# A change to a kernel

A Trainium2 kernel in raw Bass. Each change is traced through the code before it is run; then its result is given, and at the end why.

## The inputs

From the reference program:

~~~python
D_MODEL = 1024
BATCH = 1
SEQ = 2048
DEPTH = 1
D_MIX = D_MODEL
D_GLA = D_MIX // 2
D_CONV = D_MIX - D_GLA
GLA_HEADS = 4
GLA_DV = D_GLA // GLA_HEADS
GLA_DK = GLA_DV // 2
GLA_DQK = GLA_HEADS * GLA_DK
GLA_LOWRANK = 16
GATE_NORMALIZER = 16.0
CHUNK = 64
CONF_KERNEL = 31
CONF_GROUPS = 4
FFN_HIDDEN = 2816
FFN_KERNEL = 3
N_MOD = 6
EPS = 1e-6
SPLITS = (GLA_DQK, 2 * GLA_DQK, 2 * GLA_DQK + D_GLA, 2 * GLA_DQK + 2 * D_GLA,
          2 * GLA_DQK + 2 * D_GLA + GLA_LOWRANK)
IN_COLS = 2 * GLA_DQK + 2 * D_GLA + GLA_LOWRANK + 2 * D_CONV
kernel_name = "hymba_gla_conformer_convffn_adaln"
_drawn_inputs = setup_inputs
def setup_inputs(seed: int = 0) -> dict:
    key = jax.random.key(seed)
    ks = jax.random.split(key, 22)
    def nrm(k, shape, scale):
        return jax.random.normal(k, shape, jnp.float32) * scale
    F2 = 2 * FFN_HIDDEN
    return {
        "x": nrm(ks[0], (BATCH, SEQ, D_MODEL), 1.0),
        "c": nrm(ks[1], (BATCH, D_MODEL), 1.0),
        "ada_w": nrm(ks[2], (DEPTH, D_MODEL, N_MOD * D_MODEL), D_MODEL ** -0.5),
        "ada_b": nrm(ks[3], (DEPTH, N_MOD * D_MODEL), 0.02),
        "norm1_g": 1.0 + nrm(ks[4], (DEPTH, D_MODEL), 0.02),
        "w_in": nrm(ks[5], (DEPTH, D_MODEL, IN_COLS), D_MODEL ** -0.5),
        "w_alpha": nrm(ks[6], (DEPTH, GLA_LOWRANK, GLA_DQK), GLA_LOWRANK ** -0.5),
        "b_alpha": nrm(ks[7], (DEPTH, GLA_DQK), 0.1),
        "gla_norm_g": 1.0 + nrm(ks[8], (DEPTH, GLA_DV), 0.02),
        "conf_dw_w": nrm(ks[9], (DEPTH, CONF_KERNEL, D_CONV), CONF_KERNEL ** -0.5),
        "conf_dw_b": nrm(ks[10], (DEPTH, D_CONV), 0.02),
        "conf_gn_g": 1.0 + nrm(ks[11], (DEPTH, D_CONV), 0.02),
        "conf_gn_b": nrm(ks[12], (DEPTH, D_CONV), 0.02),
        "conf_pw_w": nrm(ks[13], (DEPTH, D_CONV, D_CONV), D_CONV ** -0.5),
        "conf_pw_b": nrm(ks[14], (DEPTH, D_CONV), 0.02),
        "w_out": nrm(ks[15], (DEPTH, D_MIX, D_MODEL), D_MIX ** -0.5),
        "norm2_g": 1.0 + nrm(ks[16], (DEPTH, D_MODEL), 0.02),
        "w_up": nrm(ks[17], (DEPTH, D_MODEL, F2), D_MODEL ** -0.5),
        "ffn_dw_w": nrm(ks[18], (DEPTH, FFN_KERNEL, F2), FFN_KERNEL ** -0.5),
        "ffn_dw_b": nrm(ks[19], (DEPTH, F2), 0.02),
        "w_down": nrm(ks[20], (DEPTH, FFN_HIDDEN, D_MODEL), FFN_HIDDEN ** -0.5),
        "final_g": 1.0 + nrm(ks[21], (D_MODEL,), 0.02),
    }
def setup_inputs(seed=0):
    import zlib
    import numpy as np
    out = dict(_drawn_inputs(seed))
    spreads = {}
    factors = {'norm1_g': 3.88,
     'gla_norm_g': 7.395,
     'conf_dw_b': 27.143,
     'conf_gn_g': 64.0,
     'conf_gn_b': 64.0,
     'conf_pw_b': 57.264,
     'norm2_g': 13.232,
     'ffn_dw_b': 14.087,
     'final_g': 7.694}
    for name, (base, spread) in spreads.items():
        noise = np.random.default_rng([zlib.crc32(name.encode()), seed]).standard_normal(out[name].shape)
        drawn = base * np.exp(spread * noise) if base else spread * noise
        out[name] = __import__('jax').numpy.asarray(drawn.astype(out[name].dtype))
    for name, factor in factors.items():
        out[name] = (out[name] * factor).astype(out[name].dtype)
    return out
~~~

## The kernel

This version passes the check below. Parts that the changes do not touch are left out, as marked.

~~~python
from contextlib import ExitStack
import concourse.bass as bass
from concourse import mybir
F32 = mybir.dt.float32
F32R = mybir.dt.float32r
U8 = mybir.dt.uint8
ALU = mybir.AluOpType
ACT = mybir.ActivationFunctionType
P = 128
SEQ, D = 2048, 1024
KD = D // P
HALF = 1024
NHALF = SEQ // HALF
TT = HALF // P
NB = HALF // 512
CHUNK = 64
NCH = HALF // CHUNK
HEADS, DK, DV = 4, 64, 128
LOWRANK = 16
D_GLA = D_CONV = 512
TAPS = 31
HALO = TAPS - 1
FH = 2816
HT = FH // P
NG = HT // 2
FTAPS = 3
EPS = 1e-6
GATE = 16.0
COL_Q, COL_K, COL_V, COL_G = 0, 256, 512, 1024
COL_A = 1536
COL_UVAL = COL_A + LOWRANK
COL_UGATE = COL_UVAL + D_CONV
S_A = 0
S_U = 1
S_QK = 9
S_V = 13
S_G = 17
S_PW = 21
S_OUT = 25
S_FFN = 33
NSLAB = S_FFN + 3 * HT
PER = dict(
# ... lines 43 to 45 left out
    x_in=64, x_again=64, fg_in=16, out_stored=16 * TT,
# ... lines 47 to 55 left out
    u_in=2 * HT, conv_half=2 * HT, conv_ready=2 * HT, silu_ready=HT, s_prod=HT, s_hi=HT, s_lo=HT,
    down_done=NG * TT, down_added=NG * TT, final_done=TT,
)
CREDIT = dict(split_done=2, slab_done=2, h_lo=1, conv_ready=4, down_done=8, down_added=1, y_added=1, y_tr=1,
              pwout_lo=1)
def build(nc, x, c, ada_w, ada_b, norm1_g, w_in, w_alpha, b_alpha, gla_norm_g, conf_dw_w, conf_dw_b,
          conf_gn_g, conf_gn_b, conf_pw_w, conf_pw_b, w_out, norm2_g, w_up, ffn_dw_w, ffn_dw_b, w_down,
          final_g, out):
    with ExitStack() as ctx:
        def sb(name, shape, dt=F32):
            return ctx.enter_context(nc.sbuf_tensor(name, shape, dt))
        sem = {n: ctx.enter_context(nc.semaphore(n)) for n in PER}
        once = {n: ctx.enter_context(nc.semaphore(n)) for n in (
            "vec_in", "ident_zero", "ident_ready", "mask_one", "mask_tri", "mask_ready", "ones_set", "center_ready",
            "consts_set", "vec_tr", "vec_ready", "c_silu", "mod_done", "mod_ready", "scale_ready", "alpha_in",
            "ada_in0", "ada_in1")}
        def at(name, h, k, passed=0):
            const = h * PER[name] + k + CREDIT.get(name, 0)
            return sem[name], passed + const if const else passed
        arena_at = -(-nc.sbuf_base // 32) * 32
        arena = sb("arena", [P, 15650])
        act_hi = sb("act_hi", [P, KD, HALF], F32R)
        act_lo = sb("act_lo", [P, KD, HALF], F32R)
        resid = sb("resid", [P, TT, D])
# ... lines 80 to 82 left out
        tmp = sb("tmp", [P, 2048])
        ident = sb("ident", [P, P])
        ones = sb("ones", [P, P])
        center = sb("center", [P, P])
        mask = sb("mask", [P, 2 * P], U8)
        vecs = sb("vecs", [P, 127])
        cw = sb("cw", [P, 4 * TAPS])
        fw = sb("fw", [P, FTAPS * 2 * HT])
        mod = sb("mod", [P, 6 * KD])
        scale1 = sb("scale1", [P, KD])
        scale2 = sb("scale2", [P, KD])
        alpha = sb("alpha", [LOWRANK, 256])
        c_col = sb("c_col", [P, KD])
# ... lines 96 to 100 left out
        c_act = sb("c_act", [P, KD])
        def view(at_, n):
            return arena[:, at_:at_ + n]
# ... lines 104 to 106 left out
        q_st = view(6144, 4096).rearrange("p (a t) -> p a t", a=4)
        USLOT = HALO + HALF
        conv_buf = [view(10240 + i * USLOT, USLOT) for i in range(5)]
# ... lines 110 to 116 left out
        UB = 1026
# ... lines 118 to 131 left out
        ps = [ctx.enter_context(nc.psum_tensor(f"ps{i}", [P, 1024], F32)) for i in range(4)]
        block = ctx.enter_context(nc.Block())
        V_G1, V_G2, V_ADAB, V_GLAG, V_BA, V_CB, V_GG, V_GB, V_PB, V_FB = 0, 8, 16, 64, 65, 67, 71, 75, 79, 83
        def rows(ap, p=P):
            return ap.rearrange("o (a p) -> (o a) p", p=p)
        w_in2, w_out2, w_up2, pw2 = w_in[0], w_out[0], w_up[0], conf_pw_w[0]
        w_down2, ada2 = w_down[0], ada_w[0]
        def slab_src(s):
            if s >= S_OUT:
                w, col = w_out2, (s - S_OUT) * P
            elif s >= S_PW:
                w, col = pw2, (s - S_PW) * P
            elif s >= S_QK:
                w, col = w_in2, (s - S_QK) * P
            elif s >= S_U:
                i = (s - S_U) // 2
                w, col = w_in2, (COL_UVAL if (s - S_U) % 2 else COL_UGATE) + i * P
            else:
                w, col = w_in2, COL_A
            return w.rearrange("(k p) n -> p k n", p=P)[:, :, col:col + P]
        def vec_rows(n):
            return tmp[:, n * P:(n + 1) * P]
        def ada_buf(n):
            return arena[:, n * 4096:(n + 1) * 4096].rearrange("p (k n) -> p k n", k=KD)
        @block.sync
        def _(sp):
            sp.dma_start(vec_rows(0)[0:8, :], rows(norm1_g)).then_inc(once["vec_in"], 16)
            sp.dma_start(vec_rows(0)[8:16, :], rows(norm2_g)).then_inc(once["vec_in"], 16)
            sp.dma_start(vec_rows(0)[16:64, :], rows(ada_b)).then_inc(once["vec_in"], 16)
            sp.dma_start(vec_rows(0)[64:65, :], gla_norm_g).then_inc(once["vec_in"], 16)
            sp.dma_start(vec_rows(0)[65:67, :], rows(b_alpha)).then_inc(once["vec_in"], 16)
            for n, v in enumerate((conf_dw_b, conf_gn_g, conf_gn_b, conf_pw_b)):
                sp.dma_start(vec_rows(0)[67 + 4 * n:71 + 4 * n, :], rows(v)).then_inc(once["vec_in"], 16)
            sp.dma_start(vec_rows(0)[83:127, :], rows(ffn_dw_b)).then_inc(once["vec_in"], 16)
            sp.dma_start(vec_rows(1)[0:124, :], conf_dw_w[0].rearrange("k (a p) -> (k a) p", p=P)).then_inc(once["vec_in"], 16)
            ffn_rows = ffn_dw_w[0].rearrange("k (a p) -> (k a) p", p=P)
            sp.dma_start(vec_rows(2)[0:88, :], ffn_rows[0:88, :]).then_inc(once["vec_in"], 16)
            sp.dma_start(vec_rows(3)[0:44, :], ffn_rows[88:132, :]).then_inc(once["vec_in"], 16)
            sp.dma_start(c_col[:, :], c.rearrange("o (p k) -> (o p) k", p=P)).then_inc(once["vec_in"], 16)
            sp.dma_start(alpha[:, :], w_alpha[0]).then_inc(once["alpha_in"], 16)
            ada_v = ada2.rearrange("(p k) n -> p k n", p=P)
            for n in range(12):
                if n >= 2:
                    sp.wait_ge(once["mod_done"], n - 1)
                sp.dma_start(ada_buf(n % 2), ada_v[:, :, n * 512:(n + 1) * 512]).then_inc(once[f"ada_in{n % 2}"], 16)
            def load(h, s, slot, src, k=0, n=1024):
                sp.wait_ge(*at("split_done", h, s - 2, k))
                dst = raw[slot][:, 0:n]
                if len(src.shape) == 3:
                    dst = dst.rearrange("p (k n) -> p k n", n=P)
                sp.dma_start(dst, src).then_inc(sem[f"raw_in{slot}"], 16)
            up_v = w_up2.rearrange("(k p) n -> p k n", p=P)
            for h in range(NHALF):
                for s in range(S_FFN):
                    load(h, s, s % 3, slab_src(s), n=512 if S_PW <= s < S_OUT else 1024)
                def up(g, s, k):
                    for i in range(4):
                        col = g * 256 + (FH if i % 2 else 0) + (i // 2) * P
                        load(h, s + i, (s + i) % 3, up_v[:, :, bass.ds(col, P)], k)
                def down(g, s, k):
                    for i in range(2):
                        load(h, s + i, (s + i) % 3, w_down2[bass.ds(g * 256 + i * P, P), :], k)
                up(0, S_FFN, 0)
                with sp.Fori(0, NG // 2) as gg:
                    for b in range(2):
                        up(gg * 2 + (b + 1), S_FFN + 4 + 6 * b, gg * 12)
                        down(gg * 2 + b, S_FFN + 8 + 6 * b, gg * 12)
                down(NG - 1, NSLAB - 2, 0)
        @block.gpsimd
        def _(pool):
            pool.sem_inc(sem["split_done"], CREDIT["split_done"])
            nc.gpsimd.memset(ident[:, :], 0.0).then_inc(once["ident_zero"], 1)
            pool.wait_ge(once["ident_zero"], 1)
            nc.gpsimd.affine_select(out=ident[:, :], in_=ident[:, :], compare_op=ALU.not_equal, fill=1.0, base=0,
                                    pattern=[[-1, P]], channel_multiplier=1).then_inc(once["ident_ready"], 1)
            mask_f = tmp[:, 512:768].rearrange("p (a i) -> p a i", a=2)
            nc.gpsimd.memset(mask_f, 1.0).then_inc(once["mask_one"], 1)
            pool.wait_ge(once["mask_one"], 1)
            nc.gpsimd.affine_select(out=mask_f, in_=mask_f, compare_op=ALU.is_ge, fill=0.0, base=0,
                                    pattern=[[0, 2], [1, P]], channel_multiplier=-1).then_inc(once["mask_tri"], 1)
            pool.wait_ge(once["mask_tri"], 1)
            nc.gpsimd.memset(mask_f[0:CHUNK, :, CHUNK:P], 0.0).then_inc(once["mask_tri"], 1)
            pool.wait_ge(once["mask_tri"], 2)
            nc.gpsimd.tensor_copy(mask[:, :], tmp[:, 512:768]).then_inc(once["mask_ready"], 1)
            def split(h, s, k, kr, n=1024, down=None, downs=0):
                slot = s % 3
                pool.wait_ge(*at(f"raw_in{slot}", h, 16 * (s // 3 + 1), kr * 16))
                r = raw[slot][:, 0:n]
                if down is not None:
                    nc.gpsimd.tensor_tensor(r, r, gt2_row, ALU.mult).then_inc(sem["down_scaled"], 1)
                    pool.wait_ge(*at("down_scaled", h, down + 1, downs))
                pool.wait_ge(*at("slab_done", h, s - 2, k))
                pool.sem_inc(sem["slot_taken"], 1)
                nc.gpsimd.tensor_scalar(w_hi[slot][:, 0:n], r, 1.0, 0.0, ALU.mult, ALU.add).then_inc(sem["split_hi"], 1)
                pool.wait_ge(*at("split_hi", h, s + 1, k))
                nc.gpsimd.tensor_tensor(w_lo[slot][:, 0:n], r, w_hi[slot][:, 0:n].bitcast(F32), ALU.subtract)\
                    .then_inc(sem["split_done"], 1)
            for h in range(NHALF):
                with pool.Fori(0, S_PW // 3) as j:
                    for i in range(3):
                        split(h, i, j * 3, j)
                for s in range(S_PW, S_FFN):
                    split(h, s, 0, 0, n=512 if s < S_OUT else 1024)
                for s in range(S_FFN, S_FFN + 4):
                    split(h, s, 0, 0)
                pool.wait_ge(*at("gt2_ready", h, 1))
                with pool.Fori(0, NG // 2) as gg:
                    for b in range(2):
                        s0 = S_FFN + 4 + 6 * b
                        for i in range(4):
                            split(h, s0 + i, gg * 12, gg * 4)
                        for i in range(4, 6):
                            split(h, s0 + i, gg * 12, gg * 4, down=2 * b + i - 4, downs=gg * 4)
                for i in range(2):
                    split(h, NSLAB - 2 + i, 0, 0, down=HT - 2 + i)
        def pf(s):
            return f"pfree{s % 2}", s // 2
        @block.tensor
        def _(pe):
            for n in ("slab_done", "y_tr", "down_done"):
                pe.sem_inc(sem[n], CREDIT[n])
            mm = nc.tensor.matmul
            pe.wait_ge(once["vec_in"], 14 * 16)
            pe.wait_ge(once["ident_ready"], 1)
            for n, r in enumerate((127, 124, 88, 44)):
                last = nc.tensor.transpose(ps[3][:, n * P:n * P + r], vec_rows(n)[0:r, :], ident[0:r, 0:r])
            last.then_inc(once["vec_tr"], 1)
            pe.wait_ge(once["c_silu"], 1)
            for n in range(12):
                pe.wait_ge(once[f"ada_in{n % 2}"], 16 * (n // 2 + 1))
                for m in range(4):
                    for k in range(KD):
                        last = mm(ps[2][:, 4 * n + m:4 * n + m + 1], ada_buf(n % 2)[:, k, m * P:(m + 1) * P],
                                  c_act[:, k:k + 1], start=(k == 0), stop=(k == KD - 1))
                last.then_inc(once["mod_done"], 1)
            def norm_transposes(h, w):
                for j in range(16):
                    blk, k = j // 8, j % 8
                    if k == 0:
                        pe.wait_ge(*at("xh_ready", h, w * TT + 4 * blk + 4))
                    if j >= 4:
                        pe.wait_ge(*at("hs_ready", h, w * 16 + j - 3))
                    dst = ps[2 + j % 4 // 2][:, j % 2 * 512:j % 2 * 512 + 512]
                    for t in range(4):
                        last = nc.tensor.transpose(dst[:, t * P:(t + 1) * P],
                                                   xhat[:, 4 * blk + t, k * P:(k + 1) * P], ident[:, :])
                    last.then_inc(sem["norm_tr"], 1)
            def project(dst, slot, K):
                wh = w_hi[slot][:, :].rearrange("p (k n) -> p k n", n=P)
                wl = w_lo[slot][:, :].rearrange("p (k n) -> p k n", n=P)
                for nb in range(NB):
                    cols = slice(nb * 512, nb * 512 + 512)
                    for k in range(K):
                        mm(dst[:, cols], wh[:, k, :], act_hi[:, k, cols], start=(k == 0), stop=False)
                        mm(dst[:, cols], wh[:, k, :], act_lo[:, k, cols], start=False, stop=False)
                        last = mm(dst[:, cols], wl[:, k, :], act_hi[:, k, cols], start=False, stop=(k == K - 1))
                last.then_inc(sem["slab_done"], 1)
            def slab(h, s):
                pe.wait_ge(*at("split_done", h, s + 1))
                pe.wait_ge(*at(pf(s)[0], h, pf(s)[1]))
                project(ps[s % 2], s % 3, 4 if S_PW <= s < S_OUT else KD)
            def turn(src, dst, done):
                for t in range(TT):
                    last = nc.tensor.transpose(dst[:, t * P:(t + 1) * P], src[:, t * P:(t + 1) * P], ident[:, :])
                last.then_inc(sem[done], 1)
            def turn_v(h, i):
                pe.wait_ge(*at(pf(S_V + i)[0], h, pf(S_V + i)[1] + 1))
                if i < 2:
                    pe.wait_ge(*at("z_read", h, 1))
                else:
                    pe.wait_ge(*at("v_ready", h, i - 1))
                turn(t_buf[i % 2], ps[2 + i % 2], "v_tr")
            def turn_y(h, m):
                pe.wait_ge(*at(pf(S_OUT + m)[0], h, pf(S_OUT + m)[1] + 1))
                pe.wait_ge(*at("y_added", h, m - 1))
                turn(t_buf[m % 2], ps[2 + m % 2], "y_tr")
            def scores(h, tt):
# ... lines 309 to 321 left out
            def keys_values(h, tt):
                pe.wait_ge(*at("sckt_read", h, tt + 1))
                if tt:
                    pe.wait_ge(*at("state_ready", h, 2 * tt))
                for par in range(2):
                    t = slice(64 * par, 64 * par + 64)
                    for head in range(HEADS):
                        hp, hd = head // 2, head % 2
                        last = mm(ps[3][64 * hd:64 * hd + 64, par * 512 + hp * P:par * 512 + hp * P + P],
                                  k_out[t, hp, tt * P + 64 * hd:tt * P + 64 * hd + 64], v_tok[t, tt, head * DV:(head + 1) * DV],
                                  start=True, stop=True)
                last.then_inc(sem["kv_done"], 1)
# ... lines 334 to 346 left out
            def up(h, s, k, ht, b):
                for i in range(2):
                    pe.wait_ge(*at("split_done", h, s + i + 1, k))
                    pe.wait_ge(*at("pfree0" if i else "pfree1", h, (17 if i else 16) + b, ht))
                    project(ps[0 if i else 1], (s + i) % 3, KD)
# ... lines 352 to 366 left out
                                last.then_inc(sem["slab_done"], 1)
                    last.then_inc(sem["down_done"], 1)
                pe.wait_ge(*at("down_done", h, g0 * TT + TT, g * TT))
                pe.sem_inc(sem["slab_done"], 1)
            for h in range(NHALF):
# ... lines 372 to 382 left out
                last.then_inc(sem["z_done"], 1)
                for s in range(S_U + 1, S_PW):
                    slab(h, s)
                    if S_V < s <= S_V + 4:
                        turn_v(h, s - S_V - 1)
                pe.wait_ge(*at("qk_in", h, 4))
                pe.wait_ge(*at("v_ready", h, 4))
# ... lines 390 to 445 left out
        @block.scalar
        def _(act):
            A = nc.scalar.activation
            act.wait_ge(once["vec_in"], 14 * 16)
            A(c_act[:, :], c_col[:, :], ACT.Silu).then_inc(once["c_silu"], 1)
            act.wait_ge(once["vec_tr"], 1)
            A(vecs[:, :], ps[3][:, 0:127], ACT.Copy)
            A(cw[:, :], ps[3][:, P:P + 124], ACT.Copy)
            A(fw[:, 0:88], ps[3][:, 2 * P:2 * P + 88], ACT.Copy)
            A(fw[:, 88:132], ps[3][:, 3 * P:3 * P + 44], ACT.Copy).then_inc(once["vec_ready"], 1)
            act.wait_ge(once["vec_ready"], 1)
            act.wait_ge(once["scale_ready"], 1)
            def rstd(h, w, src, k):
                act.wait_ge(*at(src, h, k))
                for t in range(TT):
                    if t:
                        act.wait_ge(*at("sumsq", h, w * TT + t))
                    A(junk, resid[:, t, :], ACT.Square, accum_out=stat[:, t:t + 1]).then_inc(sem["sumsq"], 1)
                act.wait_ge(*at("sumsq", h, w * TT + TT))
                A(stat[:, TT:2 * TT], stat[:, 0:TT], ACT.Ln, bias=eps_col[:, 0:1], scale=1.0 / D).then_inc(sem["ln_done"], 1)
                act.wait_ge(*at("ln_done", h, w + 1))
                A(stat[:, TT:2 * TT], stat[:, TT:2 * TT], ACT.Exp, scale=-0.5).then_inc(sem["rstd_ready"], 1)
            def modulate(h, w, scale, shift):
                for j in range(16):
                    k = j % 8
                    act.wait_ge(*at("norm_tr", h, w * 16 + j + 1))
                    act.wait_ge(*at("h_lo", h, w * 16 + j - 1))
                    A(hs[j % 2], ps[2 + j % 4 // 2][:, j % 2 * 512:j % 2 * 512 + 512], ACT.Identity,
                      scale=scale[:, k:k + 1], bias=mod[:, shift + k:shift + k + 1]).then_inc(sem["hs_ready"], 1)
            def free(s, ins):
                ins.then_inc(sem[pf(s)[0]], 1)
            def sigmoid(h, i):
                s = S_U + 2 * i
                act.wait_ge(*at("slab_done", h, s + 1))
                if i >= 2:
                    act.wait_ge(*at("u_split", h, 2 * i - 3))
                free(s, A(t_buf[i % 2], ps[s % 2][:, :], ACT.Sigmoid))
            for h in range(NHALF):
                act.wait_ge(*at("out_stored", h, 0))
                x_t = x[0].rearrange("(a p) d -> p a d", p=P)
                for n in range(4):
                    act.dma_start(resid[:, 2 * n:2 * n + 2, :], x_t[:, h * TT + 2 * n:h * TT + 2 * n + 2, :]).then_inc(sem["x_in"], 16)
                rstd(h, 0, "x_in", 64)
                modulate(h, 0, scale1, 0)
                act.wait_ge(*at("z_done", h, 1))
                for a in range(2):
                    b = vecs[:, V_BA + a:V_BA + a + 1]
                    A(q_in[:, a, :], ps[2 + a][:, :], ACT.Abs, bias=b)
                    ins = A(k_in[:, a, :], ps[2 + a][:, :], ACT.Identity, bias=b)
                ins.then_inc(sem["z_read"], 1)
                act.wait_ge(*at("z_read", h, 1))
                A(q_in, q_in, ACT.Exp, scale=-1.0).then_inc(sem["z_exp"], 1)
                act.wait_ge(*at("z_exp", h, 1))
# ... lines 499 to 513 left out
                def v_ready(i):
                    act.wait_ge(*at("v_tr", h, i + 1))
                    A(v_tok[:, :, i * DV:(i + 1) * DV], ps[2 + i % 2][:, :].rearrange("p (t c) -> p t c", t=TT),
                      ACT.Copy).then_inc(sem["v_ready"], 1)
# ... lines 518 to 556 left out
                for i in range(4):
                    act.wait_ge(*at("gn_done", h, i + 1))
                    A(conv_buf[i][:, 0:HALF], conv_buf[i][:, 0:HALF], ACT.Silu, scale=vecs[:, V_GG + i:V_GG + i + 1],
                      bias=vecs[:, V_GB + i:V_GB + i + 1]).then_inc(sem["gn_silu"], 1)
                for i in range(4):
                    s = S_PW + i
                    act.wait_ge(*at("slab_done", h, s + 1))
                    act.wait_ge(*at("pwout_lo", h, i - 1))
                    free(s, A(t_buf[i % 2], ps[s % 2][:, :], ACT.Identity, bias=vecs[:, V_PB + i:V_PB + i + 1]))
                act.wait_ge(*at("o_lo", h, 4))
                for n in range(4):
                    act.dma_start(resid[:, 2 * n:2 * n + 2, :], x_t[:, h * TT + 2 * n:h * TT + 2 * n + 2, :])\
                        .then_inc(sem["x_again"], 16)
                act.wait_ge(*at("pwout_lo", h, 4))
                for m in range(KD):
                    s = S_OUT + m
                    act.wait_ge(*at("slab_done", h, s + 1))
                    act.wait_ge(*at("y_tr", h, m - 1))
                    free(s, A(t_buf[m % 2], ps[s % 2][:, :], ACT.Copy, scale=mod[:, 16 + m:17 + m]))
                act.wait_ge(*at("y_tr", h, 8))
                rstd(h, 1, "y_added", 8)
                modulate(h, 1, scale2, 24)
# ... lines 579 to 607 left out
                    act.dma_start(out_t[:, h * TT + t:h * TT + t + 1, :], resid[:, t:t + 1, :]).then_inc(sem["out_stored"], 16)
            act.wait_ge(sem["out_stored"], NHALF * PER["out_stored"])
        @block.vector
        def _(dve):
            V = nc.vector
# ... lines 613 to 617 left out
            V.memset(ffn_halo[:, :, :], 0.0)
            V.memset(eps_col[:, :], EPS).then_inc(once["consts_set"], 1)
            dve.wait_ge(once["ident_ready"], 1)
            dve.wait_ge(once["ones_set"], 1)
            V.tensor_tensor(center[:, :], ident[:, :], ones[:, :], ALU.subtract).then_inc(once["center_ready"], 1)
            dve.wait_ge(once["vec_ready"], 1)
            dve.wait_ge(once["mod_done"], 12)
            V.tensor_tensor(mod[:, :], ps[2][:, 0:6 * KD], vecs[:, V_ADAB:V_ADAB + 6 * KD], ALU.add)\
                .then_inc(once["mod_ready"], 1)
            dve.wait_ge(once["mod_ready"], 1)
            V.scalar_tensor_tensor(scale1[:, :], mod[:, 8:16], 1.0, vecs[:, V_G1:V_G1 + 8], ALU.add, ALU.mult)
            V.scalar_tensor_tensor(scale2[:, :], mod[:, 32:40], 1.0, vecs[:, V_G2:V_G2 + 8], ALU.add, ALU.mult)\
                .then_inc(once["scale_ready"], 1)
            dve.wait_ge(once["mask_ready"], 1)
            def normed(h, w):
                dve.wait_ge(*at("rstd_ready", h, w + 1))
                for t in range(TT):
                    V.tensor_scalar(xhat[:, t, :], resid[:, t, :], stat[:, TT + t:TT + t + 1], None, ALU.mult)\
                        .then_inc(sem["xh_ready"], 1)
            def split(h, hi, lo, src, name, n, passed=0):
                V.tensor_copy(hi, src).then_inc(sem[name + "_hi"], 1)
                dve.wait_ge(*at(name + "_hi", h, n, passed))
                V.tensor_tensor(lo, src, hi.bitcast(F32), ALU.subtract).then_inc(sem[name + "_lo"], 1)
            def split_norm(h, w):
                for j in range(16):
                    blk, k = j // 8, j % 8
                    cols = slice(blk * 512, blk * 512 + 512)
                    dve.wait_ge(*at("hs_ready", h, w * 16 + j + 1))
                    split(h, act_hi[:, k, cols], act_lo[:, k, cols], hs[j % 2], "h", w * 16 + j + 1)
            for h in range(NHALF):
                dve.wait_ge(*at("slab_done", h, 0))
                normed(h, 0)
                split_norm(h, 0)
                V.memset(scanmask, 1.0).then_inc(sem["mask_set"], 1)
                dve.wait_ge(*at("mask_set", h, 1))
                V.memset(scanmask[:, 0:HALF:CHUNK], 0.0).then_inc(sem["mask_set"], 1)
                dve.wait_ge(*at("slab_done", h, S_A + 1))
                V.tensor_copy(a_lr[0:LOWRANK, :], ps[0][0:LOWRANK, :]).then_inc(sem["pfree0"], 1)
                dve.wait_ge(*at("mask_set", h, 2))
                dve.wait_ge(*at("zl_ready", h, 1))
                V.scalar_tensor_tensor(k_in, k_in, 0.0, q_in, ALU.min, ALU.subtract).then_inc(sem["log_decay"], 1)
                dve.wait_ge(*at("log_decay", h, 1))
                for a in range(2):
                    ins = V.tensor_tensor_scan(cum[:, a, :], scanmask, k_in[:, a, :], 0.0, ALU.mult, ALU.add)
                ins.then_inc(sem["cum_ready"], 1)
                dve.wait_ge(*at("cum_ready", h, 1))
                cum_c = cum.rearrange("p a (c t) -> p (a c) t", t=CHUNK)
                out_c = k_out.rearrange("p a (c t) -> p (a c) t", t=CHUNK)
                shape = [P, 2 * NCH, CHUNK]
                V.tensor_tensor(out_c, cum_c, cum_c[:, :, CHUNK // 2 - 1:CHUNK // 2].to_broadcast(shape), ALU.subtract)\
                    .then_inc(sem["ref_ready"], 1)
                V.memset(q_st[64:128, 0, :], 0.0)
                V.memset(q_st[64:128, 2, :], 0.0)
                V.memset(q_st[0:64, 1, :], 0.0)
                V.memset(q_st[0:64, 3, :], 0.0)
                dve.wait_ge(*at("ref_exp", h, 1))
                V.tensor_tensor(out_c, cum_c[:, :, CHUNK - 1:CHUNK].to_broadcast(shape), cum_c, ALU.subtract)\
                    .then_inc(sem["last_ready"], 1)
                def glu(i):
                    s = S_U + 2 * i + 1
                    buf = conv_buf[i + 1]
                    V.tensor_copy(buf[:, 0:HALO], conv_halo[:, i, :])
                    dve.wait_ge(*at("slab_done", h, s + 1))
                    dve.wait_ge(*at(pf(s - 1)[0], h, pf(s - 1)[1] + 1))
                    V.tensor_tensor(buf[:, HALO:HALO + HALF], ps[s % 2][:, :], t_buf[i % 2], ALU.mult)\
                        .then_inc(sem["u_split"], 1)
                    dve.wait_ge(*at("u_split", h, 2 * i + 1))
                    dve.sem_inc(sem[pf(s)[0]], 1)
                    V.tensor_copy(conv_halo[:, i, :], buf[:, HALF:HALF + HALO]).then_inc(sem["u_split"], 1)
                def taps(i, first, last):
                    dst = conv_buf[i][:, 0:HALF]
                    for k in range(first, last):
                        src = conv_buf[i + 1][:, k:k + HALF]
                        w = cw[:, 4 * k + i:4 * k + i + 1]
                        if k == 0:
                            dve.wait_ge(*at("u_split", h, 2 * i + 2))
                            ins = V.tensor_scalar(dst, src, w, vecs[:, V_CB + i:V_CB + i + 1], ALU.mult, ALU.add)
                        else:
                            ins = V.scalar_tensor_tensor(dst, src, w, dst, ALU.mult, ALU.add)
                        ins.then_inc(sem["conv_tap"], 1)
                        dve.wait_ge(*at("conv_tap", h, TAPS * i + k + 1))
                def queries(a):
                    s = S_QK + a
                    dve.wait_ge(*at("slab_done", h, s + 1))
                    q = ps[s % 2]
                    V.scalar_tensor_tensor(q_in[:, a, :], q[:, :], DK ** -0.5, q_in[:, a, :], ALU.mult, ALU.mult)
                    for hd in range(2):
                        d = slice(64 * hd, 64 * hd + 64)
                        ins = V.scalar_tensor_tensor(q_st[d, 2 * a + hd, :], q[d, :], DK ** -0.5, cum[d, a, :],
                                                     ALU.mult, ALU.mult)
                    ins.then_inc(sem["qk_in"], 1)
                    dve.wait_ge(*at("qk_in", h, a + 1))
                    dve.sem_inc(sem[pf(s)[0]], 1)
                def keys(a):
                    s = S_QK + 2 + a
                    dve.wait_ge(*at("slab_done", h, s + 1))
                    V.tensor_tensor(k_in[:, a, :], ps[s % 2][:, :], k_in[:, a, :], ALU.mult)
                    V.tensor_tensor(k_out[:, a, :], ps[s % 2][:, :], k_out[:, a, :], ALU.mult).then_inc(sem["qk_in"], 1)
                    dve.wait_ge(*at("qk_in", h, a + 3))
                    dve.sem_inc(sem[pf(s)[0]], 1)
                glu(0)
                taps(0, 0, 15)
                glu(1)
                taps(0, 15, TAPS)
                glu(2)
                taps(1, 0, 15)
                glu(3)
                dve.wait_ge(*at("exps_ready", h, 1))
                taps(1, 15, 22)
                queries(0)
                taps(1, 22, 28)
                queries(1)
                taps(1, 28, TAPS)
                taps(2, 0, 4)
                keys(0)
                taps(2, 4, 11)
                keys(1)
                taps(2, 11, TAPS)
                taps(3, 0, TAPS)
                def read_scores(tt):
                    dve.wait_ge(*at("o_done", h, tt - 1) if tt else at("v_tr", h, 4))
                    dve.wait_ge(*at("sckt_done", h, tt + 1))
                    for hd in range(2):
                        V.copy_predicated(sc_sb[tt % 2][:, hd].rearrange("p a i -> p (a i)"), mask[:, :],
                                          ps[2][:, hd * 512:hd * 512 + 2 * P])
                    V.tensor_copy(k_out[:, :, tt * P:(tt + 1) * P], ps[2][:, 2 * P:4 * P].rearrange("p (a d) -> p a d", a=2)).then_inc(sem["sckt_read"], 1)
# ... lines 744 to 793 left out
                        .then_inc(sem["y_added"], 1)
# ... lines 795 to 802 left out
                def add_down(g, g0, first=0, last=TT):
                    for tt in range(first, last):
                        dve.wait_ge(*at("down_done", h, g0 * TT + tt + 1, g * TT))
                        V.tensor_tensor(resid[:, tt, :], ps[2 + tt % 2][:, :], resid[:, tt, :], ALU.add)\
                            .then_inc(sem["down_added"], 1)
# ... lines 808 to 816 left out
                                               ALU.mult, ALU.add).then_inc(sem["conv_ready"], 1)
# ... lines 818 to 843 left out
_INS = ["x", "c", "ada_w", "ada_b", "norm1_g", "w_in", "w_alpha", "b_alpha", "gla_norm_g", "conf_dw_w", "conf_dw_b",
        "conf_gn_g", "conf_gn_b", "conf_pw_w", "conf_pw_b", "w_out", "norm2_g", "w_up", "ffn_dw_w", "ffn_dw_b",
        "w_down", "final_g"]
def kernel(**inputs):
# ... lines 848 to 853 left out
    for name in _INS:
        a = _np.ascontiguousarray(inputs[name])
        arrays[f"in_{name}_dram"] = a
        args.append(nc.dram_tensor(f"in_{name}_dram", a.shape, _mybir.dt.from_np(a.dtype), kind="ExternalInput").ap())
    args.append(nc.dram_tensor("out_0_dram", (1, SEQ, D), F32, kind="ExternalOutput").ap())
# ... lines 859 to 862 left out
~~~

## The check

Each version is built for the chip and then run in the instruction-level simulator with its race detector on. The run must end, and the outputs must be finite and agree with the reference within bounds. A version can fail by a data race, a semaphore race, a deadlock, NaN or inf, wrong values, a read of memory that it has not written, or a refusal by the build. The simulator fills memory that was never written with NaN and refuses most reads of bytes that still belong to an earlier tile. The race detector takes semaphore waits and drains, with what follows from them, as order. Queue order serves between TensorE's matmuls and transposes, except in the row-tile case below; on another engine it does not order a compute instruction's write after an earlier compute instruction's read, whatever the distance. It also counts as data races, when nothing orders them, two engines on one PSUM bank and 32-partition quadrant, reads included; two matmuls from different row tiles of one tiling mode into one bank and quadrant; and two Pool instructions in which different Q7 cores both read or both write the same 16 partitions, the cores being counted from each operand's start partition. A wait on an engine's compute instruction covers its earlier compute instructions. Most reads of SBUF or PSUM bytes last written under another tensor's name are refused, padding included.

## Change 1, to the kernel above

~~~diff
--- before.py
+++ after.py
@@ -56,7 +56,7 @@
     u_in=2 * HT, conv_half=2 * HT, conv_ready=2 * HT, silu_ready=HT, s_prod=HT, s_hi=HT, s_lo=HT,
     down_done=NG * TT, down_added=NG * TT, final_done=TT,
 )
-CREDIT = dict(split_done=2, slab_done=2, h_lo=1, conv_ready=4, down_done=8, down_added=1, y_added=1, y_tr=1,
+CREDIT = dict(split_done=2, slab_done=3, h_lo=1, conv_ready=4, down_done=8, down_added=1, y_added=1, y_tr=1,
               pwout_lo=1)
 def build(nc, x, c, ada_w, ada_b, norm1_g, w_in, w_alpha, b_alpha, gla_norm_g, conf_dw_w, conf_dw_b,
           conf_gn_g, conf_gn_b, conf_pw_w, conf_pw_b, w_out, norm2_g, w_up, ffn_dw_w, ffn_dw_b, w_down,
@@ -67,8 +67,8 @@
         sem = {n: ctx.enter_context(nc.semaphore(n)) for n in PER}
         once = {n: ctx.enter_context(nc.semaphore(n)) for n in (
             "vec_in", "ident_zero", "ident_ready", "mask_one", "mask_tri", "mask_ready", "ones_set", "center_ready",
-            "consts_set", "vec_tr", "vec_ready", "c_silu", "mod_done", "mod_ready", "scale_ready", "alpha_in",
-            "ada_in0", "ada_in1")}
+            "consts_set", "vec_tr", "vec_ready", "c_in", "c_silu", "mod_acc", "mod_sum", "mod_ready", "scale_ready",
+            "alpha_in", "ada_in0", "ada_in1", "ada_in2")}
         def at(name, h, k, passed=0):
             const = h * PER[name] + k + CREDIT.get(name, 0)
             return sem[name], passed + const if const else passed
@@ -151,10 +151,33 @@
             return w.rearrange("(k p) n -> p k n", p=P)[:, :, col:col + P]
         def vec_rows(n):
             return tmp[:, n * P:(n + 1) * P]
+        ADA_N = 256
+        ADA_1, ADA_ALL = 2 * D // ADA_N, 6 * D // ADA_N
         def ada_buf(n):
-            return arena[:, n * 4096:(n + 1) * 4096].rearrange("p (k n) -> p k n", k=KD)
+            if n < ADA_1:
+                buf = view(8192 + n % 3 * 2048, 2048)
+            else:
+                t = (0, 2, 6)[n % 3]
+                buf = resid[:, t:t + 2, :].rearrange("p a b -> p (a b)")
+            return buf.rearrange("p (k n) -> p k n", k=KD)
+        def acc_buf(n):
+            if n < ADA_1:
+                at_ = 14336 + n % 4 * ADA_N
+            else:
+                at_ = (7168, 9216)[n % 8 // 4] + n % 4 * ADA_N
+            return view(at_, ADA_N)
         @block.sync
         def _(sp):
+            sp.dma_start(c_col[:, :], c.rearrange("o (p k) -> (o p) k", p=P)).then_inc(once["c_in"], 16)
+            ada_v = ada2.rearrange("(p k) n -> p k n", p=P)
+            def load_ada(n):
+                if n == ADA_1:
+                    sp.wait_ge(*at("xh_ready", 0, TT))
+                if n >= 3 and not ADA_1 <= n < ADA_1 + 3:
+                    sp.wait_ge(once["mod_acc"], KD * (n - 2))
+                sp.dma_start(ada_buf(n), ada_v[:, :, n * ADA_N:(n + 1) * ADA_N]).then_inc(once[f"ada_in{n % 3}"], 16)
+            for n in range(3):
+                load_ada(n)
             sp.dma_start(vec_rows(0)[0:8, :], rows(norm1_g)).then_inc(once["vec_in"], 16)
             sp.dma_start(vec_rows(0)[8:16, :], rows(norm2_g)).then_inc(once["vec_in"], 16)
             sp.dma_start(vec_rows(0)[16:64, :], rows(ada_b)).then_inc(once["vec_in"], 16)
@@ -167,13 +190,9 @@
             ffn_rows = ffn_dw_w[0].rearrange("k (a p) -> (k a) p", p=P)
             sp.dma_start(vec_rows(2)[0:88, :], ffn_rows[0:88, :]).then_inc(once["vec_in"], 16)
             sp.dma_start(vec_rows(3)[0:44, :], ffn_rows[88:132, :]).then_inc(once["vec_in"], 16)
-            sp.dma_start(c_col[:, :], c.rearrange("o (p k) -> (o p) k", p=P)).then_inc(once["vec_in"], 16)
             sp.dma_start(alpha[:, :], w_alpha[0]).then_inc(once["alpha_in"], 16)
-            ada_v = ada2.rearrange("(p k) n -> p k n", p=P)
-            for n in range(12):
-                if n >= 2:
-                    sp.wait_ge(once["mod_done"], n - 1)
-                sp.dma_start(ada_buf(n % 2), ada_v[:, :, n * 512:(n + 1) * 512]).then_inc(once[f"ada_in{n % 2}"], 16)
+            for n in range(3, ADA_1):
+                load_ada(n)
             def load(h, s, slot, src, k=0, n=1024):
                 sp.wait_ge(*at("split_done", h, s - 2, k))
                 dst = raw[slot][:, 0:n]
@@ -184,6 +203,9 @@
             for h in range(NHALF):
                 for s in range(S_FFN):
                     load(h, s, s % 3, slab_src(s), n=512 if S_PW <= s < S_OUT else 1024)
+                    if h == 0 and 2 <= s < 10:
+                        for i in range(2):
+                            load_ada(ADA_1 + 2 * (s - 2) + i)
                 def up(g, s, k):
                     for i in range(4):
                         col = g * 256 + (FH if i % 2 else 0) + (i // 2) * P
@@ -251,19 +273,20 @@
             for n in ("slab_done", "y_tr", "down_done"):
                 pe.sem_inc(sem[n], CREDIT[n])
             mm = nc.tensor.matmul
-            pe.wait_ge(once["vec_in"], 14 * 16)
+            pe.wait_ge(once["vec_in"], 13 * 16)
             pe.wait_ge(once["ident_ready"], 1)
             for n, r in enumerate((127, 124, 88, 44)):
                 last = nc.tensor.transpose(ps[3][:, n * P:n * P + r], vec_rows(n)[0:r, :], ident[0:r, 0:r])
             last.then_inc(once["vec_tr"], 1)
-            pe.wait_ge(once["c_silu"], 1)
-            for n in range(12):
-                pe.wait_ge(once[f"ada_in{n % 2}"], 16 * (n // 2 + 1))
-                for m in range(4):
-                    for k in range(KD):
-                        last = mm(ps[2][:, 4 * n + m:4 * n + m + 1], ada_buf(n % 2)[:, k, m * P:(m + 1) * P],
-                                  c_act[:, k:k + 1], start=(k == 0), stop=(k == KD - 1))
-                last.then_inc(once["mod_done"], 1)
+            def mod_sum(first, last):
+                for n in range(first, last):
+                    pe.wait_ge(once["mod_acc"], KD * (n + 1))
+                    for m in range(2):
+                        dst, j = (ps[0], 2 * n + m) if n < ADA_1 else (ps[3], 2 * (n - ADA_1) + m)
+                        ins = mm(dst[:, j:j + 1], acc_buf(n)[:, m * P:(m + 1) * P], ones[:, 0:1], start=True, stop=True)
+                    ins.then_inc(once["mod_sum"], 1)
+            pe.wait_ge(once["ones_set"], 1)
+            mod_sum(0, ADA_1)
             def norm_transposes(h, w):
                 for j in range(16):
                     blk, k = j // 8, j % 8
@@ -300,6 +323,8 @@
                     pe.wait_ge(*at("z_read", h, 1))
                 else:
                     pe.wait_ge(*at("v_ready", h, i - 1))
+                if i == 1:
+                    pe.wait_ge(once["mod_ready"], 2)
                 turn(t_buf[i % 2], ps[2 + i % 2], "v_tr")
             def turn_y(h, m):
                 pe.wait_ge(*at(pf(S_OUT + m)[0], h, pf(S_OUT + m)[1] + 1))
@@ -383,6 +408,9 @@
                 last.then_inc(sem["z_done"], 1)
                 for s in range(S_U + 1, S_PW):
                     slab(h, s)
+                    if h == 0 and s in (S_U + 4, S_QK):
+                        pe.wait_ge(*at("z_read", h, 1))
+                        mod_sum(*((ADA_1, ADA_1 + 8) if s < S_QK else (ADA_1 + 8, ADA_ALL)))
                     if S_V < s <= S_V + 4:
                         turn_v(h, s - S_V - 1)
                 pe.wait_ge(*at("qk_in", h, 4))
@@ -446,7 +474,13 @@
         @block.scalar
         def _(act):
             A = nc.scalar.activation
-            act.wait_ge(once["vec_in"], 14 * 16)
+            x_t = x[0].rearrange("(a p) d -> p a d", p=P)
+            def load_x(h, name="x_in"):
+                for n in range(4):
+                    act.dma_start(resid[:, 2 * n:2 * n + 2, :], x_t[:, h * TT + 2 * n:h * TT + 2 * n + 2, :])\
+                        .then_inc(sem[name], 16)
+            load_x(0)
+            act.wait_ge(once["c_in"], 16)
             A(c_act[:, :], c_col[:, :], ACT.Silu).then_inc(once["c_silu"], 1)
             act.wait_ge(once["vec_tr"], 1)
             A(vecs[:, :], ps[3][:, 0:127], ACT.Copy)
@@ -454,7 +488,7 @@
             A(fw[:, 0:88], ps[3][:, 2 * P:2 * P + 88], ACT.Copy)
             A(fw[:, 88:132], ps[3][:, 3 * P:3 * P + 44], ACT.Copy).then_inc(once["vec_ready"], 1)
             act.wait_ge(once["vec_ready"], 1)
-            act.wait_ge(once["scale_ready"], 1)
+            act.wait_ge(once["consts_set"], 1)
             def rstd(h, w, src, k):
                 act.wait_ge(*at(src, h, k))
                 for t in range(TT):
@@ -481,11 +515,12 @@
                     act.wait_ge(*at("u_split", h, 2 * i - 3))
                 free(s, A(t_buf[i % 2], ps[s % 2][:, :], ACT.Sigmoid))
             for h in range(NHALF):
-                act.wait_ge(*at("out_stored", h, 0))
-                x_t = x[0].rearrange("(a p) d -> p a d", p=P)
-                for n in range(4):
-                    act.dma_start(resid[:, 2 * n:2 * n + 2, :], x_t[:, h * TT + 2 * n:h * TT + 2 * n + 2, :]).then_inc(sem["x_in"], 16)
+                if h:
+                    act.wait_ge(*at("out_stored", h, 0))
+                    load_x(h)
                 rstd(h, 0, "x_in", 64)
+                act.wait_ge(once["scale_ready"], 1)
+                act.wait_ge(once["mask_ready"], 1)
                 modulate(h, 0, scale1, 0)
                 act.wait_ge(*at("z_done", h, 1))
                 for a in range(2):
@@ -564,9 +599,8 @@
                     act.wait_ge(*at("pwout_lo", h, i - 1))
                     free(s, A(t_buf[i % 2], ps[s % 2][:, :], ACT.Identity, bias=vecs[:, V_PB + i:V_PB + i + 1]))
                 act.wait_ge(*at("o_lo", h, 4))
-                for n in range(4):
-                    act.dma_start(resid[:, 2 * n:2 * n + 2, :], x_t[:, h * TT + 2 * n:h * TT + 2 * n + 2, :])\
-                        .then_inc(sem["x_again"], 16)
+                load_x(h, "x_again")
+                act.wait_ge(once["scale_ready"], 2)
                 act.wait_ge(*at("pwout_lo", h, 4))
                 for m in range(KD):
                     s = S_OUT + m
@@ -620,15 +654,21 @@
             dve.wait_ge(once["ident_ready"], 1)
             dve.wait_ge(once["ones_set"], 1)
             V.tensor_tensor(center[:, :], ident[:, :], ones[:, :], ALU.subtract).then_inc(once["center_ready"], 1)
-            dve.wait_ge(once["vec_ready"], 1)
-            dve.wait_ge(once["mod_done"], 12)
-            V.tensor_tensor(mod[:, :], ps[2][:, 0:6 * KD], vecs[:, V_ADAB:V_ADAB + 6 * KD], ALU.add)\
-                .then_inc(once["mod_ready"], 1)
-            dve.wait_ge(once["mod_ready"], 1)
-            V.scalar_tensor_tensor(scale1[:, :], mod[:, 8:16], 1.0, vecs[:, V_G1:V_G1 + 8], ALU.add, ALU.mult)
-            V.scalar_tensor_tensor(scale2[:, :], mod[:, 32:40], 1.0, vecs[:, V_G2:V_G2 + 8], ALU.add, ALU.mult)\
-                .then_inc(once["scale_ready"], 1)
-            dve.wait_ge(once["mask_ready"], 1)
+            def mod_acc(first, last):
+                for n in range(first, last):
+                    if 4 <= n < ADA_1:
+                        dve.wait_ge(once["mod_sum"], n - 3)
+                    elif n >= ADA_1 + 8:
+                        dve.wait_ge(once["mod_sum"], n - 7)
+                    dve.wait_ge(once[f"ada_in{n % 3}"], 16 * (n // 3 + 1))
+                    buf, acc = ada_buf(n), acc_buf(n)
+                    for k in range(KD):
+                        if k == 0:
+                            ins = V.tensor_scalar(acc, buf[:, k, :], c_act[:, k:k + 1], None, ALU.mult)
+                        else:
+                            dve.wait_ge(once["mod_acc"], KD * n + k)
+                            ins = V.scalar_tensor_tensor(acc, buf[:, k, :], c_act[:, k:k + 1], acc, ALU.mult, ALU.add)
+                        ins.then_inc(once["mod_acc"], 1)
             def normed(h, w):
                 dve.wait_ge(*at("rstd_ready", h, w + 1))
                 for t in range(TT):
@@ -644,15 +684,35 @@
                     cols = slice(blk * 512, blk * 512 + 512)
                     dve.wait_ge(*at("hs_ready", h, w * 16 + j + 1))
                     split(h, act_hi[:, k, cols], act_lo[:, k, cols], hs[j % 2], "h", w * 16 + j + 1)
+            def mod_ready(first, src, scale, col, gain):
+                n = src.shape[1]
+                V.scalar_tensor_tensor(mod[:, first:first + n], src, float(P), vecs[:, V_ADAB + first:V_ADAB + first + n],
+                                       ALU.mult, ALU.add)\
+                    .then_inc(once["mod_ready"], 1)
+                dve.wait_ge(once["mod_ready"], 2 if first else 1)
+                V.scalar_tensor_tensor(scale[:, :], mod[:, col:col + 8], 1.0, vecs[:, gain:gain + 8], ALU.add, ALU.mult)\
+                    .then_inc(once["scale_ready"], 1)
+            dve.wait_ge(once["c_silu"], 1)
+            mod_acc(0, ADA_1)
             for h in range(NHALF):
-                dve.wait_ge(*at("slab_done", h, 0))
+                if h:
+                    dve.wait_ge(*at("slab_done", h, 0))
                 normed(h, 0)
+                if h == 0:
+                    dve.wait_ge(once["vec_ready"], 1)
+                    dve.wait_ge(once["mod_sum"], ADA_1)
+                    mod_ready(0, ps[0][:, 0:2 * ADA_1], scale1, 8, V_G1)
+                    dve.wait_ge(once["mask_ready"], 1)
                 split_norm(h, 0)
+                if h == 0:
+                    mod_acc(ADA_1, ADA_1 + 2)
                 V.memset(scanmask, 1.0).then_inc(sem["mask_set"], 1)
                 dve.wait_ge(*at("mask_set", h, 1))
                 V.memset(scanmask[:, 0:HALF:CHUNK], 0.0).then_inc(sem["mask_set"], 1)
                 dve.wait_ge(*at("slab_done", h, S_A + 1))
                 V.tensor_copy(a_lr[0:LOWRANK, :], ps[0][0:LOWRANK, :]).then_inc(sem["pfree0"], 1)
+                if h == 0:
+                    mod_acc(ADA_1 + 2, ADA_1 + 4)
                 dve.wait_ge(*at("mask_set", h, 2))
                 dve.wait_ge(*at("zl_ready", h, 1))
                 V.scalar_tensor_tensor(k_in, k_in, 0.0, q_in, ALU.min, ALU.subtract).then_inc(sem["log_decay"], 1)
@@ -666,10 +726,6 @@
                 shape = [P, 2 * NCH, CHUNK]
                 V.tensor_tensor(out_c, cum_c, cum_c[:, :, CHUNK // 2 - 1:CHUNK // 2].to_broadcast(shape), ALU.subtract)\
                     .then_inc(sem["ref_ready"], 1)
-                V.memset(q_st[64:128, 0, :], 0.0)
-                V.memset(q_st[64:128, 2, :], 0.0)
-                V.memset(q_st[0:64, 1, :], 0.0)
-                V.memset(q_st[0:64, 3, :], 0.0)
                 dve.wait_ge(*at("ref_exp", h, 1))
                 V.tensor_tensor(out_c, cum_c[:, :, CHUNK - 1:CHUNK].to_broadcast(shape), cum_c, ALU.subtract)\
                     .then_inc(sem["last_ready"], 1)
@@ -684,9 +740,10 @@
                     dve.wait_ge(*at("u_split", h, 2 * i + 1))
                     dve.sem_inc(sem[pf(s)[0]], 1)
                     V.tensor_copy(conv_halo[:, i, :], buf[:, HALF:HALF + HALO]).then_inc(sem["u_split"], 1)
-                def taps(i, first, last):
-                    dst = conv_buf[i][:, 0:HALF]
-                    for k in range(first, last):
+                def taps(first, last):
+                    for n in range(first, last):
+                        i, k = n // TAPS, n % TAPS
+                        dst = conv_buf[i][:, 0:HALF]
                         src = conv_buf[i + 1][:, k:k + HALF]
                         w = cw[:, 4 * k + i:4 * k + i + 1]
                         if k == 0:
@@ -695,7 +752,7 @@
                         else:
                             ins = V.scalar_tensor_tensor(dst, src, w, dst, ALU.mult, ALU.add)
                         ins.then_inc(sem["conv_tap"], 1)
-                        dve.wait_ge(*at("conv_tap", h, TAPS * i + k + 1))
+                        dve.wait_ge(*at("conv_tap", h, n + 1))
                 def queries(a):
                     s = S_QK + a
                     dve.wait_ge(*at("slab_done", h, s + 1))
@@ -715,25 +772,30 @@
                     V.tensor_tensor(k_out[:, a, :], ps[s % 2][:, :], k_out[:, a, :], ALU.mult).then_inc(sem["qk_in"], 1)
                     dve.wait_ge(*at("qk_in", h, a + 3))
                     dve.sem_inc(sem[pf(s)[0]], 1)
-                glu(0)
-                taps(0, 0, 15)
-                glu(1)
-                taps(0, 15, TAPS)
-                glu(2)
-                taps(1, 0, 15)
-                glu(3)
+                cut = (0, 12, 24, 32, 32, 38, 45, 52) if h == 0 else (0, 15, 31, 46, 53, 59, 66, 73)
+                for i in range(4):
+                    glu(i)
+                    if h == 0:
+                        mod_acc(ADA_1 + (4, 6, 8, 12)[i], ADA_1 + (6, 8, 12, 16)[i])
+                    if i < 3:
+                        taps(cut[i], cut[i + 1])
                 dve.wait_ge(*at("exps_ready", h, 1))
-                taps(1, 15, 22)
+                taps(cut[3], cut[4])
+                if h == 0:
+                    dve.wait_ge(once["mod_sum"], ADA_ALL)
+                    mod_ready(2 * ADA_1, ps[3][:, 0:2 * (ADA_ALL - ADA_1)], scale2, 32, V_G2)
+                V.memset(q_st[64:128, 0, :], 0.0)
+                V.memset(q_st[64:128, 2, :], 0.0)
+                V.memset(q_st[0:64, 1, :], 0.0)
+                V.memset(q_st[0:64, 3, :], 0.0)
                 queries(0)
-                taps(1, 22, 28)
+                taps(cut[4], cut[5])
                 queries(1)
-                taps(1, 28, TAPS)
-                taps(2, 0, 4)
+                taps(cut[5], cut[6])
                 keys(0)
-                taps(2, 4, 11)
+                taps(cut[6], cut[7])
                 keys(1)
-                taps(2, 11, TAPS)
-                taps(3, 0, TAPS)
+                taps(cut[7], 4 * TAPS)
                 def read_scores(tt):
                     dve.wait_ge(*at("o_done", h, tt - 1) if tt else at("v_tr", h, 4))
                     dve.wait_ge(*at("sckt_done", h, tt + 1))
~~~

### Trace

1. The hunks, in the diff's order.
 - `CREDIT["slab_done"]` goes from 2 to 3.
 - `once` gains `c_in`, `mod_acc`, `mod_sum`, `ada_in2` and loses `mod_done`.
 - `ada_buf` becomes three 2048-word slots, in arena 8192..14336 for n<8 and in resid t=0,2,6 for n>=8. `acc_buf` is new: arena 14336..15360, then 7168..8192 and 9216..10240.
 - SP: `c_col` and three ada loads go first, n=3..7 after the vector rows, n=8..23 between slab loads 2..9.
 - PE: the adaLN matmuls become `mod_sum`, into ps[0] cols 0:16 and ps[3] cols 0:32. `turn_v(1)` gains a wait.
 - ACT: x is loaded first, and waits on `c_in`, `consts_set`, `scale_ready` and `mask_ready` change.
 - DVE: `mod_acc` and a two-part `mod_ready`, `q_st` memsets moved later, `taps` renumbered.

2. Credit. `pe.sem_inc(sem[n], CREDIT[n])` and `at` both take the constant. Pool's split of s=0 waits -2+3=1, s=1 waits 2, s=2 waits 3, all met by the credit. s=3 waits 4, that is slab 0 done. In the loop at j=1, i=0 the wait is 3+1=4, the same. Every printed use goes through `at`, so all shift together.

3. Arithmetic. `ADA_1`=2048/256=8 and `ADA_ALL`=24. `c_col[p,k]`=c[8p+k] and `ada_v` uses the same `(p k)` order, so acc[p,n] sums over k and the matmul sums over p. The multiplier `float(P)` needs `ones` to hold 1/128. The memset is on a left-out line, but `center = ident - ones` is a mean-removing matrix only with 1/128. n=0..7 give mod 0..15 and n=8..23 give 16..47. `scale2` reads mod 32:40, inside the second part.

4. Ada slots and counts. n=3 waits `mod_acc` 8, all of n=0; n=7 waits 40, through n=4. n=8 waits `xh_ready` 8, n=9 and 10 follow it on SP, and n=11 waits 72, through n=8. `ada_in2` sees n=2,5,8, and DVE waits 16*(8//3+1)=48 for n=8. Can two loads share a semaphore in flight? Each load follows consumption of n-3, directly or through `xh_ready` after `mod_acc(0, ADA_1)`. The warning of the Trainium skill's DMA page about counts filled by another transfer is met.

5. Does loading ada into resid overwrite x too early? `normed` is the last reader and `xh_ready` 8 covers all eight tiles. ACT's Square reads precede `rstd_ready`, which DVE waited on. x returns by `load_x(h, "x_again")` after `o_lo` 4, far behind DVE's last `mod_acc`. Any other view in resid is on left-out lines; slots 0, 2, 6 skip exactly 2048 words at t=4.

6. Accumulators. n=4 waits `mod_sum` 1, so n=0 has been read. n=16 waits 9, sum 8 done, and shares 7168 with n=8. n=20 waits 13 and shares 9216 with n=12. Inside one n, `dve.wait_ge(once["mod_acc"], KD * n + k)` orders the chain, as the Trainium skill's VectorE page requires for a same-engine read after write.

7. Arena neighbours. `q_st` is 6144..10240, so second-part accumulators lie in its a=1 and a=3 planes. The memsets now follow `mod_sum` 24, so PE has read them all. `qk_in`, from a later DVE instruction, covers the memsets for PE. conv_buf[1] begins at 11294 and overlaps old ada slots, whose DVE reads are covered by later waits on DVE's own counters. conv_buf[3] and [4] overlap accumulators 14336..15360, read before `mod_sum` 8. `xhat`, `scanmask`, `a_lr` and `junk` are defined on left-out lines, so overlap with them cannot be settled.

8. PSUM. DVE reads ps[0] in `mod_ready` while PE moves on to transposes in ps[2] and ps[3]. Slab 0 writes ps[0] from act_hi, which DVE fills only after `mod_ready`; PE's wait for act_hi is on a left-out line. For ps[3], PE waits `z_read` 1 before `mod_sum(8,16)`, so ACT's z reads are over. The next printed writer, `turn_v(1)`, waits `mod_ready` 2. Each column has its own `start=True, stop=True`, so clearing the bank's bits loses no open sum.

9. Removed waits. ACT no longer waits `scale_ready` before `rstd`; `consts_set` covers `eps_col`. `modulate` follows `scale_ready` 1, whose producer waited on `mod_ready` 1. The old ordering of `hs` after the mask scratch in tmp is replaced by ACT's own `mask_ready` wait. The vector copies out of ps[3] precede norm transposes because ACT waits `vec_ready` before `rstd`. DVE waits `vec_ready` before reading `vecs`. `vec_in` now has 9+1+1+2=13 loads, and 13*16 is awaited. Gates are read after `scale_ready` 2.

10. Does interleaving close a cycle? SP at s=2 waits for `normed`, which needs ada 0..7, x, `c_col` and the vector rows, and no slab. At s=3, n=11 needs n=8, accumulated after `split_norm`, which needs `mod_sum` 8 and no later slab.
 - At s=4, n=13 needs n=10, after slab 0.
 - At s=5, n=15 needs n=12, after `glu(0)` and slab 2; loads 0..5 are out.
 - At s=6, n=17 needs n=14, after `glu(1)` and slab 4.
 - At s=7, n=19 needs n=16, after `glu(2)`: slab 6, behind PE's `mod_sum(8,16)` after slab 5. That needs n=15, issued at s=5, and load 6 is already out.
 - At s=9, n=23 needs n=20 after `glu(3)` and slab 8; load 8 is out.

11. PE then runs slab 9 (load 9 precedes n=22) and waits for `mod_acc` 192. DVE reaches it before `queries(0)`, with n=20..23 waiting on sums 13..16, already made after slab 5. ps[1] for slab 9 needs four frees, all from sigmoids. No back edge appears.

12. Taps. h=0 runs 0-12, 12-24, 24-32, then nothing, 32-38, 38-45, 45-52, 52-124. n=31 starts i=1 and waits `u_split` 4, from `glu(1)`, already issued. Its destination conv_buf[1] was last read by tap 30, already awaited. h=1 cuts 15, 31, 46, 53, 59, 66, 73 reproduce the old order. Every count rises to 124.

13. Operands. `mod_ready` has one PSUM tensor and one SBUF tensor on DVE, both from partition 0. The matmuls are fp32 from SBUF into one bank. No SBUF tensor is added, so space is unchanged.

14. No printed line shows a fault. The riskiest new access is the ada load into resid, closed by `sp.wait_ge(*at("xh_ready", 0, TT))`. The remaining doubt is overlap with unseen views, which would be a data race where nothing orders it. The forecast is a pass.

Verdict before the run: it passes the check (chance of passing: 77 in 100).

### Result

The version passed the check.

## Why change 1 passed

A near version failed with a data race:

~~~text
RaceCondition: Single-core race (core 0)
WRITE(tmp) without proper synchronization with prior op READ(tmp) which is Pool instruction #11, but this WRITE is only synchronized with Pool instructions through #7.
Prior Instruction I-514 :  PL TensorCopy wait:S[mask_tri]>=2 out=[dt.uint8@mask_set:[[256, 128], [1, 256]]] in=[dt.float32@tmp_set+512:[[2048, 128], [1, 256]]]  update:S[mask_ready]++1
[cut]
~~~

From that version to this one:

~~~diff
--- before.py
+++ after.py
@@ -521,4 +521,5 @@
                 rstd(h, 0, "x_in", 64)
                 act.wait_ge(once["scale_ready"], 1)
+                act.wait_ge(once["mask_ready"], 1)
                 modulate(h, 0, scale1, 0)
                 act.wait_ge(*at("z_done", h, 1))
@@ -664,5 +665,5 @@
                     for k in range(KD):
                         if k == 0:
-                            ins = V.tensor_scalar(acc, buf[:, k, :], c_act[:, k:k + 1], float(P), ALU.mult, ALU.mult)
+                            ins = V.tensor_scalar(acc, buf[:, k, :], c_act[:, k:k + 1], None, ALU.mult)
                         else:
                             dve.wait_ge(once["mod_acc"], KD * n + k)
@@ -686,5 +687,6 @@
             def mod_ready(first, src, scale, col, gain):
                 n = src.shape[1]
-                V.tensor_tensor(mod[:, first:first + n], src, vecs[:, V_ADAB + first:V_ADAB + first + n], ALU.add)\
+                V.scalar_tensor_tensor(mod[:, first:first + n], src, float(P), vecs[:, V_ADAB + first:V_ADAB + first + n],
+                                       ALU.mult, ALU.add)\
                     .then_inc(once["mod_ready"], 1)
                 dve.wait_ge(once["mod_ready"], 2 if first else 1)
~~~

The easiest place to break was the mask scratch in `tmp`. Pool builds the mask in `tmp[:, 512:768]`, then reads it with `nc.gpsimd.tensor_copy(mask[:, :], tmp[:, 512:768])`.

In the old kernel DVE waited on `mask_ready` before `normed`. That order reached ACT's `modulate` through `xh_ready`, the transposes and `norm_tr`. The change moves DVE's wait behind `normed`, and it stays behind the `scale_ready` increment, so neither signal carries it.

ACT's `act.wait_ge(once["mask_ready"], 1)` before `modulate` now supplies the order. The near version lacks that line. Its message gives a WRITE(tmp) against the Pool TensorCopy that updates `mask_ready`. The writer is not named. It is likely one of the first two `hs` writes, since from the third on the `h_lo` wait carries DVE's own `mask_ready` wait; the definition of `hs` is left out.

The deciding rule is the checker's: a write must be ordered by semaphores after an earlier read on another engine. The Trainium skill agrees that engines are unsynchronized apart from semaphores. The other two hunks order nothing: they move the factor `float(P)` from the `k == 0` product to the whole sum in `mod_ready`, which changes the values.

The load of `ada_w` into `resid` is held by `sp.wait_ge(*at("xh_ready", 0, TT))`. The pass settles nothing about the chip.

The trace in hindsight. The forecast was right. Step 9 decided it: "replaced by ACT's own `mask_ready` wait" is the line whose absence raced in the near version, although the last step ranked the resid load as riskier. Recounted: 13 vector loads, `mod_acc` 40 for n=7, 72 for n=11 and 192 at the end, `mod_sum` 9 and 13, planes at 7168 and 9216.

Steps 3, 5, 7 and 8 leaned on left-out lines: the value in `ones`, other views of resid, the views named in step 7, and PE's wait before slab 0. The pass settles for the simulator that none of these gives a race or values out of bounds.

To carry over. When a wait moves later on one engine, list every engine that got its order through signals sent after the old place, and check that each writer of the shared scratch still has a wait on the scratch's last reader.
